# A change to a kernel

A Trainium2 kernel in Tile. Each change is traced through the code before it is run; then its result is given, and at the end why.

## The inputs

From the reference program:

~~~python
D_MODEL = 1024
BATCH = 1
SEQ = 1024
DEPTH = 1
GRID_W = 64
CTX_LEN = 256
MIX_WIDTH = D_MODEL
POOL_WIDTH = MIX_WIDTH // 2
N_POOL_GROUPS = 4
POOL_GROUP_DIM = POOL_WIDTH // N_POOL_GROUPS
POOL_WINDOWS = (2, 4, 8, 16)
ATTN_WIDTH = MIX_WIDTH - POOL_WIDTH
N_HEADS = 8
HEAD_DIM = ATTN_WIDTH // N_HEADS
NA_KH = 8
NA_KW = 16
NA_QB = 16
NA_KB = 32
NA_NCB = GRID_W // NA_QB
D_FF = 4 * D_MODEL
N_MOD = 6
EPS = 1e-6
kernel_name = 'hybrid_pool_natten_dit_block'
_drawn_inputs = setup_inputs
def setup_inputs(seed: int = 0) -> dict:
    key = jax.random.key(seed)
    ks = jax.random.split(key, 17)
    D = D_MODEL
    nrm = jax.random.normal
    return {
        'x': nrm(ks[0], (BATCH, SEQ, D), jnp.float32),
        'c': nrm(ks[1], (BATCH, D), jnp.float32),
        'ctx': nrm(ks[2], (BATCH, CTX_LEN, D), jnp.float32),
        'c_ctx': nrm(ks[3], (D,), jnp.float32),
        'w_mod': nrm(ks[4], (DEPTH, D, N_MOD * D), jnp.float32) * (0.5 * D ** -0.5),
        'b_mod': nrm(ks[5], (DEPTH, N_MOD * D), jnp.float32) * 0.02,
        'g_pre_mix': 1.0 + 0.1 * nrm(ks[6], (DEPTH, D), jnp.float32),
        'g_post_mix': 1.0 + 0.1 * nrm(ks[7], (DEPTH, D), jnp.float32),
        'g_pre_mlp': 1.0 + 0.1 * nrm(ks[8], (DEPTH, D), jnp.float32),
        'g_post_mlp': 1.0 + 0.1 * nrm(ks[9], (DEPTH, D), jnp.float32),
        'w_in': nrm(ks[10], (DEPTH, D, POOL_WIDTH + 3 * ATTN_WIDTH), jnp.float32) * D ** -0.5,
        'pool_w': nrm(ks[11], (DEPTH, N_POOL_GROUPS, POOL_GROUP_DIM, POOL_GROUP_DIM), jnp.float32) * POOL_GROUP_DIM ** -0.5,
        'pool_scale': 1.0 + 0.1 * nrm(ks[12], (DEPTH, POOL_WIDTH), jnp.float32),
        'rpb': 0.1 * nrm(ks[13], (DEPTH, N_HEADS, 2 * NA_KH - 1, 2 * NA_KW - 1), jnp.float32),
        'w_out': nrm(ks[14], (DEPTH, MIX_WIDTH, D), jnp.float32) * MIX_WIDTH ** -0.5,
        'w_mlp_in': nrm(ks[15], (DEPTH, D, D_FF), jnp.float32) * D ** -0.5,
        'w_mlp_out': nrm(ks[16], (DEPTH, D_FF, D), jnp.float32) * D_FF ** -0.5,
    }
def setup_inputs(seed=0):
    import zlib
    import numpy as np
    out = dict(_drawn_inputs(seed))
    spreads = {}
    factors = {'rpb': 8.0}
    for name, (base, spread) in spreads.items():
        noise = np.random.default_rng([zlib.crc32(name.encode()), seed]).standard_normal(out[name].shape)
        drawn = base * np.exp(spread * noise) if base else spread * noise
        out[name] = __import__('jax').numpy.asarray(drawn.astype(out[name].dtype))
    for name, factor in factors.items():
        out[name] = (out[name] * factor).astype(out[name].dtype)
    return out
~~~

## The kernel

This version passes the check below. Parts that the changes do not touch are left out, as marked.

~~~python
from contextlib import ExitStack, contextmanager
from itertools import chain, islice
import numpy as np
import concourse.bass as bass
import concourse.tile as tile
from concourse import mybir
from concourse.masks import make_identity
from concourse._compat import with_exitstack
F32 = mybir.dt.float32
F32R = mybir.dt.float32r
AF = mybir.ActivationFunctionType
ALU = mybir.AluOpType
# ... lines 13 to 22 left out
HD = 64
# ... lines 24 to 29 left out
QR, QC = 16, 8
NM = GW // QC
NLOC = 3 * P
NKEY = NLOC + CTX
# ... lines 34 to 50 left out
        lo, hi = w // 2, w - 1 - w // 2
# ... lines 52 to 64 left out
def hybrid_block(ctx, tc, x, ctx_in, w_mod, b_mod, gp1, gp2, w_in, pool_w, rpb, w_out, w1, w2, vectors,
                 mask, edge, out):
    nc = tc.nc
    sub, mul, add = ALU.subtract, ALU.mult, ALU.add
    const = ctx.enter_context(tc.tile_pool(name="const", bufs=1))
    wraw = ctx.enter_context(tc.tile_pool(name="wraw", bufs=4))
    whl = ctx.enter_context(tc.tile_pool(name="whl", bufs=8))
# ... lines 72 to 76 left out
    def sm(name, n, bufs=1):
        return small.tile([P, n], F32, tag=name.split("_")[0], name=name, bufs=bufs)
# ... lines 79 to 81 left out
    def in_order(*engines):
# ... lines 83 to 85 left out
        yield last
        assert nc.cur_bb is block
        for i in block.bb.instructions[n:]:
            if i.engine in engines:
                if i.engine in last:
                    tc.add_manual_dep(i, last[i.engine].name,
                                      mybir.DependencyInfo(mybir.DependencyClass.NoSync, mybir.DependencyReason.DATA),
                                      reason="order")
                last[i.engine] = i
    tiles = lambda a: a.rearrange("(r m c) d -> m r c d", r=QR, m=NM)
# ... lines 96 to 103 left out
        nc.scalar.activation(junk, src, AF.Square, scale=D ** -0.5, accum_out=ms)
    def rsqrt_of(name, ms, more=None):
        v = sm(f"v{name}", 1, 4)
        if more is None:
# ... lines 108 to 110 left out
        r = sm(f"r{name}", 1, 4)
        nc.gpsimd.tensor_tensor(r, v, nhalf, ALU.pow)
        return r
    def high_part(src, hi, factor=1.0):
        if factor == 1.0:
            nc.scalar.copy(hi, src)
        else:
            nc.scalar.activation(hi, src, AF.Copy, scale=factor)
    def low_part(src, hi, lo, factor=1.0):
        if factor == 1.0:
            nc.vector.tensor_tensor(lo, src, hi.bitcast(F32), sub)
        else:
            nc.vector.scalar_tensor_tensor(lo, src, factor, hi.bitcast(F32), mul, sub)
    def split(src, hi, lo, factor=1.0):
        high_part(src, hi, factor)
        low_part(src, hi, lo, factor)
# ... lines 127 to 131 left out
    def step_split(src, hi, lo, factor=1.0):
# ... lines 133 to 142 left out
    def high_low(name, raw, factor=1.0):
        hi = whl.tile([P, 1024], F32R, tag="hl", name=f"{name}h")
        lo = whl.tile([P, 1024], F32R, tag="hl", name=f"{name}l")
        split(raw, hi, lo, factor)
        return hi, lo
    def add_to(to, more):
        nc.gpsimd.dma_start(to, more, accum_op=add)
# ... lines 150 to 157 left out
    def modulated(tmp, name, src, scale, shift, hi, lo, n, on_act=False, kept=None):
        h = tmp.tile([P, 512], F32, tag="t", name=f"{name}t", bufs=7)[:, :n] if kept is None else kept
        if on_act:
            nc.scalar.activation(h, src, AF.Identity, bias=shift, scale=scale)
            nc.scalar.copy(hi, h)
# ... lines 163 to 165 left out
        nc.vector.tensor_tensor(lo, h, hi.bitcast(F32), sub)
# ... lines 167 to 175 left out
    def mod_sum(name, c, alloc, sT):
        acc = mod_begin(name, c, alloc)
        yield acc
        for k in range(KT):
            mod_add(acc, mod_part(name, c, k), sT, k)
            yield acc
# ... lines 182 to 208 left out
    with tc.tile_pool(name="ps1", bufs=6, space=PSUM) as ps1, tc.tile_pool(name="tmp1", bufs=3) as tmp:
# ... lines 210 to 241 left out
        se = sm("se", 16)
# ... lines 243 to 249 left out
        def squares(name, t):
            jk = page(f"jk{name}")
            ms = sm(f"ms_{name}", 1, 4)
# ... lines 253 to 264 left out
        def by_bands(copy, h, ks):
            for k in ks:
                if xT[k] is None:
                    xT[k] = page(f"xT{k}")
                to = xT[k].rearrange("p (m r c) -> p m r c", m=NM, r=QR)[:, :, 8 * h : 8 * h + 8]
                copy(to, pts[h][k].rearrange("p (r m c) -> p m r c", m=NM, c=QC))
        on_act, on_dve = nc.scalar.copy, nc.vector.tensor_copy
# ... lines 272 to 312 left out
        def mod_kept(q, pm):
            mr = tmp.tile([P, 256], F32, tag="mrow", name=f"mrow{q}", bufs=2)
            nc.scalar.copy(mr, pm[:, :256])
# ... lines 316 to 321 left out
        def shift_scale(q, mr):
# ... lines 323 to 327 left out
            for v in range(2):
# ... lines 329 to 332 left out
                else:
                    nc.vector.scalar_tensor_tensor(s1[v][:, hs], pv[:, 0, v], -1.0, b_sh[:, hs], mul, sub)
# ... lines 335 to 351 left out
        def kept_sums(b, j):
            if up[j] is None:
                up[j] = page(f"u{j}")
            nc.scalar.copy(up[j].rearrange("p (r m c) -> p m r c", r=QR, m=NM)[:, 4 * b : 4 * b + 4],
# ... lines 356 to 360 left out
        wu0h, wu0l = (whl.tile([P, 1024], F32R, tag="hl", name=f"wu0{n}") for n in "hl")
# ... lines 362 to 368 left out
        nc.scalar.copy(wu0h, raw_u[0])
# ... lines 370 to 373 left out
        nc.vector.tensor_tensor(wu0l, raw_u[0], wu0h.bitcast(F32), sub)
# ... lines 375 to 407 left out
        def stored_sum(name, place, a, b):
            stored[name] = dram.tile([P, 4, 512], F32, tag=f"tok{name}", name=f"tok{name}")
            for i, (to, ai, bi) in enumerate(zip(quarter(place), quarter(a), quarter(b))):
                nc.vector.tensor_tensor(to, ai, bi, add)
                nc.sync.dma_start(stored[name][:, i], to)
                yield
# ... lines 414 to 431 left out
        for _ in stored_sum("S1", "A22", "A21", "A22"):
            pass
# ... lines 434 to 436 left out
        for _ in stored_sum("S3", "A21", "A21", "A11"):
            pass
        combined_more("T1", "B11")
        sums = chain(stored_sum("S2", "A11", "A22", "A11"), stored_sum("S4", "A12", "A12", "A11"))
        for _ in islice(sums, 4):
            pass
# ... lines 443 to 462 left out
        for what, n in (("w", 0), ("c", 0), ("c", 1), ("s", 2), ("c", 2), ("c", 3), ("w", 1), ("c", 4), ("c", 5), ("w", 2),
# ... lines 464 to 469 left out
            else:
                for _ in islice(sums, n):
                    pass
        for j in (2, 3):
            kept_sums(1, j)
        for _ in sums:
            pass
        rest = []
        def background(n):
            for _ in range(n):
                while rest:
                    try:
                        next(rest[0])
                        break
                    except StopIteration:
                        rest.pop(0)
        accs = {}
        kept_row = dram.tile([P, D], F32, tag="row", name="row")
        def mod_parts(name, c, n):
            accs[name] = mod_begin(name, c, page)
            yield
            for k in range(n):
# ... lines 492 to 494 left out
                yield
        def column_sums(name, acc, to, bank):
            nc.scalar.copy(acc[:, :256], mod_sums_of(name, acc, bank))
            mod_out(name, acc)
            nc.gpsimd.dma_start(to, gates[name].rearrange("o (k p) -> p (o k)", p=P))
# ... lines 500 to 508 left out
        pwh, pwl = (tmp.tile([P, 512], F32R, tag=f"pw{n}", name=f"pw{n}", bufs=1) for n in "hl")
        dT = []
        def pooled(g, up):
# ... lines 512 to 531 left out
            nc.vector.scalar_tensor_tensor(dp[:, lo : SEQ - hi], cur[:, : SEQ - w + 1], 1.0 / w,
                                           up[:, lo : SEQ - hi], mul, sub)
            nc.vector.tensor_tensor(ed[:, :lo], ed[:, :lo], edg[:, g, :lo], mul)
            nc.vector.tensor_tensor(dp[:, :lo], ed[:, :lo], up[:, :lo], sub)
            if hi:
                nc.vector.tensor_tensor(ed[:, 8 : 8 + hi], ed[:, 8 : 8 + hi], edg[:, g, 8 : 8 + hi], mul)
                nc.vector.tensor_tensor(dp[:, SEQ - hi :], ed[:, 8 : 8 + hi], up[:, SEQ - hi :], sub)
# ... lines 539 to 553 left out
        def context_kept(j):
            nc.scalar.copy(kc[:, j], pkc[j][:, :CTX])
# ... lines 556 to 581 left out
        def pool_mixed(g):
            mp = mix["A11"][g] = wraw.tile([P, 1024], F32R, tag="raw", name=f"mix0_{g}")
            split(pools[g][:, :512], mp[:, :512], mp[:, 512:], -1.0)
        def difference_split(g):
            dT.append([])
            for b in range(2):
# ... lines 588 to 590 left out
                split(differences[g][:, 4 * b : 4 * b + 4], bands(hi), bands(lo))
# ... lines 592 to 595 left out
        with tc.issue_after(last[ET.DVE]), tc.issue_after(last[ET.Activation]):
            for i in range(2):
                ps = bank(f"pvc{i}")
                token_group(ps, wgt, ctx_tok(i))
                nc.scalar.copy(vcp[:, i * 512 : (i + 1) * 512], ps)
                if i == 0:
                    difference(1)
                    split(pwt.rearrange("p g d -> p (g d)"), pwh, pwl)
# ... lines 604 to 614 left out
        def token_operand(name, raw):
            rows_of[name] = []
            for i in range(4):
                h = page(f"{name}h{i}", F32R)
                split(raw[i], h[:, :512], h[:, 512:])
                rows_of[name].append((h[:, :512], h[:, 512:]))
                yield
        order = ("B11", "B21", "T2", "T1", "B22")
        pairs = [(n, of) for n in order for of in "KQ"] + [("T3", "K"), ("T4", "K"), ("T3", "Q"), ("T4", "Q")]
        raws, weights = {}, {}
        def pair_load(i):
            n, of = pairs[i]
            raws[i] = load(f"w{of}{n}", combined[n, of] if (n, of) in combined else weight_block(n, of))
        def pair_split(i):
            n, of = pairs[i]
            scale = 1.0 if of == "K" else -HD ** -0.5
            weights[n, of] = high_low(f"w{of}{n}", raws.pop(i), scale if n == "B11" else -scale)
        rows = [("sc", 4, k) for k in range(4, KT)] + [("a", 2, k) for k in range(KT)]
        def row_load(i):
            raws[rows[i]] = mod_part(*rows[i])
        def row_sum(i):
            name, _, k = rows[i]
            if name not in accs:
                accs[name] = mod_begin(name, 2, page)
            mod_add(accs[name], raws.pop(rows[i]), sx, k)
        plan = ("ww", "wr", "wr", "wr", "r", "wr", "r", "wr", "r", "w", "", "wr", "", "wr", "r", "w", "r", "w", "", "w", "", "w")
        turns = {"w": iter([(pair_load, pair_split, i) for i in range(len(pairs))]),
                 "r": iter([(row_load, row_sum, i) for i in range(len(rows))])}
        ring = [next(turns[c]) for c in "".join(plan)]
        assert next(turns["r"], None) is None and next(turns["w"], None) is None
        loads, uses = iter(ring), iter(ring)
        def fetch(n=1):
            for get, _, i in islice(loads, n):
                get(i)
        def use(step):
            for _, put, i in islice(uses, len(plan[step + 1]) if step + 1 < len(plan) else 0):
                put(i)
                fetch()
        def seventh(ps, j, a, w, begin):
            hi, lo = w
            for k in range(4):
                o = k * 256 + j * P
                three(ps, hi[:, o : o + P], lo[:, o : o + P], *rows_of[a][k], begin and k == 0, k == 3, more=not begin)
        vp = [page(f"v{i}") for i in range(4)]
        sraw = {}
        for n, m in enumerate((4, 5, 6, 7, 0, 1, 2, 3)):
            ps = bank(f"pv{m}")
            token_group(ps, wgt, lat_tok(m // 4, m % 4))
            nc.scalar.copy(vp[m // 2][:, (m % 2) * 512 : (m % 2) * 512 + 512], ps)
            with in_order(ET.SP) as loaded:
                background(2 if n < 3 else 1 if n < 7 else 0)
            if 2 <= n < 6:
                difference_split(n - 2)
            if n == 1:
                with tc.issue_after(last[ET.SP]):
                    sraw["S2"] = token_raw("S2")
            if 3 <= n < 7:
                pool_out(n - 3)
            if n == 0:
                combined_more("T2", "T1")
            if n == 4:
                with tc.issue_after(loaded[ET.SP]):
                    combined_copy("T3", "B22")
                    combined_copy("T4", "B21")
            if n == 6:
                combined_more("T3", "B12")
                combined_more("T4", "T2")
            if n == 6:
                fetch(4)
                for _ in token_operand("S2", sraw["S2"]):
                    pass
                sraw["S1"] = token_raw("S1")
        vb = [vp[m // 2][:, (m % 2) * 512 : (m % 2) * 512 + 512] for m in range(NM)]
        tabs, msk = [], []
        def mask_page():
            mskp = page("msk")[:, : 2 * NLOC]
            nc.sync.dma_start(mskp, mask)
            msk.append(mskp.rearrange("p (a i r c) -> p a i r c", a=2, i=3, r=QR))
        def tables(j):
            if j < 2:
                tabs.append([page(f"tab{j}{e}") for e in range(2)])
                for t in tabs[j]:
                    nc.gpsimd.memset(t[:, NLOC:NKEY], 0.0)
            u = wraw.tile([P, 1024], F32, tag="raw", name="U0w") if j == 0 else page(f"U{j}")
            u = u.rearrange("p (e t) -> p e t", e=2)
            for e in range(2):
# ... lines 701 to 706 stand in the diff
                for a, o in ((1, 0), (0, NKEY)):
                    for i in range(3):
# ... lines 709 to 714 stand in the diff
            name = f"{'k' if to is keys else 'q'}P{j}_{b}"
# ... lines 716 to 723 stand in the diff
            if of == "K":
                if kT[j] is None:
                    kT[j] = page(f"kT{j}")
                return kT[j][:, b * 512 : (b + 1) * 512]
            if qT[j][b] is None:
                i = j - j % 2
                qp = page(f"q{b}_{i}")
                qT[i][b], qT[i + 1][b] = qp[:, :512], qp[:, 512:]
            return query(j, b)
        operand = {"P1": ("A11", "B11"), "P2": ("A12", "B21"), "P6": ("S2", "T2"), "P5": ("S1", "T1"), "P3": ("S4", "B22"),
                   "P7": ("S3", "T3"), "P4": ("A22", "T4")}
        def kept_product(name, of, j, src):
            out = lambda i, b: result(of, i + j, b)
            if of == "Q":
                src = by_tile(src)
            if name == "P1":
                nc.scalar.copy(out(0, 1), src)
            elif name == "P2":
                nc.scalar.copy(out(0, 0), src)
            elif name == "P6":
                nc.vector.tensor_tensor(out(0, 1), src, out(0, 1), add)
            elif name == "P5":
                nc.vector.tensor_tensor(out(2, 1), out(0, 1), src, sub)
            elif name == "P3":
                nc.vector.tensor_tensor(out(2, 0), src, out(0, 1), sub)
            elif name == "P7":
                nc.vector.tensor_tensor(out(2, 1), out(2, 1), src, sub)
            else:
                nc.vector.tensor_tensor(out(0, 1), src, out(0, 1), sub)
        def half_product(name, of, j, banks):
            a, w = operand[name]
            seventh(banks[j], j, a, weights[w, of], name not in ("P2", "P3", "P4"))
        products = [(n, of) for n in ("P1", "P2", "P6", "P5", "P3") for of in "KQ"] + [("P7", "K"), ("P4", "K")]
        pool_order.__exit__(None, None, None)
        with in_order(ET.PE, ET.Pool, ET.Activation, ET.DVE, ET.SP) as pooling:
            banks = {of: [bank(f"p{of}{j}") for j in range(2)] for of in "KQ"}
            use(-1)
            for step, (n, of, j) in enumerate([(n, of, j) for n, of in products for j in range(2)]):
                half_product(n, of, j, banks[of])
                use(step)
                if step in (5, 9, 17):
                    name = {5: "S1", 9: "S4", 17: "S3"}[step]
                    parts = token_operand(name, sraw[name])
                if step in (5, 7, 9, 11, 17, 19):
                    next(parts)
                    next(parts)
                if step in (7, 11):
                    name = {7: "S4", 11: "S3"}[step]
                    sraw[name] = token_raw(name)
# ... lines 773 to 779 stand in the diff
                kept_product(n, of, j, banks[of][j])
                if step == 10:
                    kcs += [page(f"kc{n}", F32R) for n in "hl"]
                    split(kcp, *kcs)
                if step == 20:
                    parts_of(keys, 0, 0)
                if step == 22:
                    parts_of(queries, 0, 0, True)
    with (
        tc.tile_pool(name="ps_s", bufs=2, space=PSUM) as ps_s,
        tc.tile_pool(name="ps_o", bufs=1, space=PSUM) as ps_o,
        tc.tile_pool(name="att", bufs=1) as att,
    ):
        bank = lasting
        units = [(j, m) for j in range(4) for m in range(NM)]
        probs, least, sums, shares, turns, turned, fifths, heads = {}, {}, {}, {}, {}, {}, {}, {}
        pa, pz = (ps_o.tile([P, 512], F32, tag=n, name=n) for n in ("pa", "pz"))
        sides = (pa[:, 256:448], pz[:, :192])
        def scores(i):
            j, m = units[i]
            inner = 0 < m < NM - 1
            n = NKEY if inner else 4 * P
            o = 1 if m == 0 else 0
            q = queries[j, m // 4]
            ck = [a[:, j * CTX : (j + 1) * CTX] for a in kcs]
            cols = slice((m % 4) * P, (m % 4 + 1) * P)
            heads = [slice(e * HD, (e + 1) * HD) for e in range(2)]
            S = [ps_s.tile([P, 1024], F32, tag="S", name=f"S{j}_{m}_{e}") for e in range(2)]
            t0, t1 = (m - 1, m + 2) if inner else (m + o - 1, m + o + 1)
            at = 128 if inner else 256
            local = []
            for b in range(2):
                b0, b1 = max(t0, 4 * b), min(t1, 4 * b + 4)
                if b0 < b1:
                    local.append((at + (b0 - t0) * P, [a[:, (b0 - 4 * b) * P : (b1 - 4 * b) * P] for a in keys[j, b]]))
            parts = local + [(512, ck)] if inner else [(0, ck)] + local
            for c0, k in parts:
                for n_q, n_k in ((0, 0), (0, 1), (1, 0)):
                    for e, hs in enumerate(heads):
                        nc.tensor.matmul(S[e][:, c0 : c0 + k[0].shape[1]], q[n_q][hs, cols], k[n_k][hs],
                                         start=(n_q + n_k == 0), stop=(n_q == 1))
            halves = lambda a: a.rearrange("p (a b) -> p a b", a=2)
            for e in range(2):
                t = tabs[j % 2][e]
                sp = att.tile([P, NKEY], F32, tag="sp", name=f"sp{j}_{m}_{e}", bufs=6)[:, :n]
                if inner:
                    s, bt, to = S[e][:, 128:768], t[:, :NKEY], sp
                else:
                    s, to = halves(S[e][:, 0:512]), halves(sp)
                    if o:
                        bt = halves(t[:, 2 * P : 8 * P])[:, :, P:]
                    else:
                        bt = halves(t[:, NLOC : NLOC + 512])
                nm = sm(f"nm_{i}_{e}", 1, 6)
                nc.vector.tensor_tensor_reduce(out=to, in0=s, in1=bt, scale=1.0, scalar=BIG, op0=add, op1=ALU.min,
                                               accum_out=nm)
                probs[i, e] = sp
                least[i, e] = nm
        def exps(i, e):
            if e == 0:
                sums[i] = sm(f"su_{i}", 2, 4)
# ... lines 841 to 850 stand in the diff
            t = [bank(f"T{i}_{h}") for h in range(2)]
            turned[i] = t
            halves = [slice(h * HD, (h + 1) * HD) for h in range(2)]
            def both(to, src):
                for h, hs in enumerate(halves):
                    nc.tensor.transpose(to(h), src(hs), ident[hs, hs])
            both(lambda h: sides[h][:, :HD], lambda hs: shares[i][hs])
            for e in range(2 if inner else 0):
                both(lambda h: sides[h][:, (e + 1) * HD : (e + 2) * HD], lambda hs: probs[i, e][hs, 4 * P : 5 * P])
            for c in range(4):
                for e in range(2):
                    o = (4 * e + c) * HD
                    both(lambda h: t[h][:, o : o + HD], lambda hs: probs[i, e][hs, c * P : (c + 1) * P])
        def fifth_kept(i):
            n = (3 if 0 < units[i][1] < NM - 1 else 1) * HD
            fifths[i] = att.tile([P, 384], F32, tag="px", name=f"px{i}", bufs=4).rearrange("p (h t) -> p h t", h=2)
            for h in range(2):
                nc.scalar.copy(fifths[i][:, h, :n], sides[h][:, :n])
        def turn_kept(i, h, copy):
            if h == 0:
                turns[i] = page(f"pt{i}").rearrange("p (e i t) -> p e i t", e=2, i=4)
            copy(turns[i].rearrange("p e i t -> p (e i) t")[:, :, h * HD : (h + 1) * HD],
                 turned[i][h].rearrange("p (a t) -> p a t", a=8))
        def values(i):
            j, m = units[i]
            vc = [vcp[:, 0:512], vcp[:, 512:1024]]
            if 0 < m < NM - 1:
                vs = vb[m - 1 : m + 2] + vc
            else:
                o = 1 if m == 0 else 0
                vs = vc + vb[m + o - 1 : m + o + 1]
            cols = slice((i % 2) * P, (i % 2 + 1) * P)
            for c, v in enumerate(vs):
                for e in range(2):
                    f = (2 * j + e) * HD
                    nc.tensor.matmul(pa[e * HD : (e + 1) * HD, cols], v[:, f : f + HD],
                                     turns[i][:, e, c] if c < 4 else fifths[i][:, :, (e + 1) * HD : (e + 2) * HD],
                                     start=(c == 0), stop=(c == len(vs) - 1))
        def weighed(i):
            j, m = units[i]
            if m == 0:
                heads[j] = page(f"f{j}")
            to = heads[j].rearrange("p (m h t) -> p m h t", h=2, t=HD)[:, m, ::-1, ::-1]
            nc.vector.tensor_tensor(to, pa[:, (i % 2) * P : (i % 2 + 1) * P].rearrange("p (h t) -> p h t", h=2),
                                    fifths[i][:, :, :HD], mul)
        N = len(units)
        kks = (0, 1, 2, 3)
        raw_o, wo = {}, {}
        LOADS, HALVES = (8, 16, 26, 28), (12, 14, 20, 22, 32, 33, 33, 34)
        lows = []
        def high(src, hi, lo):
            nc.scalar.copy(hi, src)
            lows.append(lambda: nc.vector.tensor_tensor(lo, src, hi.bitcast(F32), sub))
        def low():
            while lows:
                lows.pop(0)()
        def mixed_split(j):
            mp = mix["A12"][j] = page(f"mix0_{4 + j}", F32R)
            high(heads[j][:, :512], mp[:, :512], mp[:, 512:])
        def weight_split(n):
            kk, cs = kks[n // 2], slice(n % 2 * 512, n % 2 * 512 + 512)
            if n % 2 == 0:
                wo[kk] = [whl.tile([P, 1024], F32R, tag="hl", name=f"wo0_{kk}{x}") for x in "hl"]
            hi, lo = wo[kk]
            high(raw_o[0, kk][:, cs], hi[:, cs], lo[:, cs])
        def weight_load(h, kk):
            raw_o[h, kk] = page(f"wor{h}_{kk}")
            nc.sync.dma_start(raw_o[h, kk].rearrange("p (a f) -> p a f", a=2), pair(w_out, kk, h * 512, 512))
        ssm = [sm(f"ssm{h}", NT) for h in range(2)]
        mp1 = {}
        def out_sums(ps, a, w, t, begin):
            for k in range(4):
                mp = mix[a][k]
                three(ps, mp[:, t * P : (t + 1) * P], mp[:, 512 + t * P : 512 + (t + 1) * P],
                      wk(w, k, 0, 0, 512), wk(w, k, 1, 0, 512), begin and k == 0, k == 3, more=not begin)
        def out_kept(h, t, ps, jk):
            hs = slice(h * 512, (h + 1) * 512)
            if t not in mp1:
                mp1[t] = page(f"mp1_{t}")
            mean_square(jk, ps, ssm[h][:, t : t + 1])
            nc.vector.tensor_tensor(mp1[t][:, hs], ps, G1[:, hs], mul)
        def out_operand(name, k, src):
            mp = mix[name][k] = page(f"{name}_{k}", F32R)
            split(src, mp[:, :512], mp[:, 512:])
        def halves_of(name):
            both = [page(f"{name}{i}") for i in range(2)]
            return [both[t // 2][:, (t % 2) * 512 : (t % 2) * 512 + 512] for t in range(4)]
        both = [page(f"ss{i}") for i in range(2)]
        sa2 = [both[k // 2][:, (k % 2) * 512 : (k % 2) * 512 + 512] for k in range(4)]
        s3, s1a = [p[:, :512] for p in pools], [p[:, 512:] for p in pools]
        def out_load(name, row, col, pool=None):
            raw = page(name) if pool is None else pool.tile([P, 1024], F32, tag="raw", name=name)
            nc.sync.dma_start(halved(raw), out_block(row, col))
            return raw
        halved = lambda t: t.rearrange("p (a f) -> p a f", a=2)
        out_block = lambda kk, col: pair(w_out, kk, col * 512, 512)
        first_pool = in_order(ET.Pool)
        first_pool.__enter__()
        last_queries = [bank(f"pqv{j}") for j in range(2)]
        with in_order(ET.PE, ET.Activation, ET.DVE, ET.SP) as projected:
# ... lines 951 to 973 stand in the diff
                    t1 = [out_load(f"to1_{kk}w", kk, 1) for kk in (0, 1)]
                    b22 = [out_load(f"bo22_{kk}w", kk, 1) for kk in (2, 3)]
                    t3 = [out_load(f"to3_{kk}w", kk, 1) for kk in (2, 3)]
                    for to, kk in zip(t1, (0, 1)):
                        add_to(halved(to), out_block(kk, 0))
                if i == N - 2:
                    G1 = gate_page("a")
                if i > 3:
                    weighed(i - 4)
                    if i % 8 == 3:
                        j = i // 8 - 1
                        add_to(s1a[j], heads[j][:, 512:])
                        add_to(sa2[j], heads[j][:, 512:])
                rest_of_bank = lambda name: pz[:, 256:]
                if i == 0:
                    gain = mod_gain(gp1, att.tile([P, 256], F32, tag="gp", name="gpa"), nc.sync)
                if i == 4:
                    mod_gate("a", accs["a"], gain, rest_of_bank)
                    mod_out("a", accs["a"])
                    accs["sh"] = page("accsh2")
                    nc.sync.dma_start(accs["sh"], kept_row)
                if i == 5:
                    column_sums("sc", accs["sc"], scale2, rest_of_bank)
                if i == 8:
                    column_sums("sh", accs["sh"], s2, rest_of_bank)
                if i in (1, 2):
                    with tc.issue_after(pooling[ET.Pool]):
                        for k in (2 * i - 2, 2 * i - 1):
                            add_to(s3[k], s1a[k])
                if i in (5, 6):
                    for k in (2 * i - 10, 2 * i - 9):
                        nc.sync.dma_start(sa2[k], s3[k])
                if 8 < i < N and i % 8 == 7:
                    j = i // 8 - 1
                    add_to(heads[j][:, :512], sa2[j])
                low()
                if i > 0 and i % 8 == 0:
                    mixed_split(i // 8 - 1)
                for n, at in enumerate(HALVES):
                    if at == i:
                        weight_split(n)
                if i < N:
                    scores(i)
                else:
                    t = i - N
                    if t == 0:
                        x, s1 = [], halves_of("so1_")
                    if t % 2 == 0:
                        xs = ps_s.tile([P, 1024], F32, tag="S", name=f"pox{t}")
                        x += [xs[:, :512], xs[:, 512:]]
                    out_sums(x[t], "A11", wo, t, True)
                    nc.scalar.copy(s1[t], x[t])
                if 1 < i <= N + 1:
                    turn(i - 2)
                    fifth_kept(i - 2)
                if i < N:
                    exps(i, 0)
                if 1 < i <= N + 1:
                    turn_kept(i - 2, 0, nc.scalar.copy)
                if i < N:
                    exps(i, 1)
                if 1 < i <= N + 1:
                    turn_kept(i - 2, 1, nc.vector.tensor_copy)
                if i < 2:
                    last_query("P4", i)
                if 0 < i <= N:
# ... lines 1040 to 1045 stand in the diff
            for t in range(4):
                out_sums(x[t], "A12", [wo[2], wo[3]], t, False)
            t2 = [out_load(f"to2_{kk}w", kk, 1, wraw) for kk in (2, 3)]
            t4 = [out_load(f"to4_{kk}w", kk, 0, wraw) for kk in (2, 3)]
            for i in range(2):
                add_to(t2[i], t1[i])
            add_to(heads[3][:, :512], sa2[3])
            for i in range(2):
                add_to(halved(t3[i]), out_block(i, 1))
            for i in range(2):
                add_to(t4[i], t2[i])
            first_pool.__exit__(None, None, None)
            wt1 = [high_low(f"to1_{t}", t1[t]) for t in range(2)]
            junk = lambda t: att.tile([P, NKEY], F32, tag="sp", name=f"jo0_{t}", bufs=6)[:, :512]
            out_operand("S2", 0, sa2[0])
            out_kept(0, 0, x[0], junk(0))
            out_operand("S2", 1, sa2[1])
            out_operand("S1", 3, s1a[3])
            out_kept(0, 1, x[1], junk(1))
            out_operand("S2", 2, sa2[2])
            out_operand("S2", 3, sa2[3])
            for t in (2, 3):
                out_kept(0, t, x[t], junk(t))
    with tc.tile_pool(name="ps2", bufs=6, space=PSUM) as ps2:
      def bank(name):
          if name[:3] == "phv" or name in ("poz_0", "poz_1") or name[:2] in ("px", "py") and name[-2:] in ("_3", "_7"):
              return lasting(name)
          return ps2.tile([P, 512], F32, tag="mm", name=name)
      with ExitStack() as tmp2:
        tmp = tmp2.enter_context(tc.tile_pool(name="tmp2", bufs=4))
        out_weights = lambda name, raw: [high_low(f"{name}_{i}", r) for i, r in enumerate(raw)]
        def out_junk(h, t):
            return tmp.tile([P, 512], F32, tag="t", name=f"jo{h}_{t}")
        def out_less(h, t, a, b):
            c = tmp.tile([P, 512], F32, tag="z", name=f"co{h}_{t}", bufs=7)
            nc.vector.tensor_tensor(c, a, b, sub)
            return c
        def out_square(h, t, c):
            mean_square(out_junk(h, t), c, ssm[h][:, t : t + 1])
        def out_gated(h, t, c):
            if t not in mp1:
                mp1[t] = page(f"mp1_{t}")
            hs = slice(h * 512, (h + 1) * 512)
            nc.vector.tensor_tensor(mp1[t][:, hs], c, G1[:, hs], mul)
        def out_bank_sums(name, a, w):
            ps = [bank(f"{name}_{t}") for t in range(4)]
            for t in range(4):
                out_sums(ps[t], a, w, t, True)
            return ps
        x1d = [dram.tile([P, D], F32, tag=f"x1_{t}", name=f"x1_{t}") for t in range(NT)]
        rows, root = {}, {}
        def row_load(t):
            rows[t] = page(f"xr{t}")
            nc.sync.dma_start(rows[t], xg[t])
        def row_root(t):
            root[t] = rsqrt_of(f"m_{t}", ssm[0][:, t : t + 1], ssm[1][:, t : t + 1])
        def row_added(t):
            xt = rows[t]
            nc.vector.scalar_tensor_tensor(xt, mp1[t], root[t], xt, mul, add)
            nc.gpsimd.dma_start(x1d[t], xt)
            if t < 4:
                row_squared(t)
        def row_squared(t):
            root[t] = sm(f"sx_{t}", 1, 4)
            mean_square(mp1[t], rows[t], root[t])
        def row_second(t):
            root[t] = rsqrt_of(f"n_{t}", root[t])
        def row_scaled(t):
            nc.vector.tensor_scalar_mul(mp1[t], rows[t], root[t])
        first_order = in_order(ET.PE)
        first = first_order.__enter__()
        s5, u2 = halves_of("so5_"), s1
        with tc.issue_after(projected[ET.DVE]), tc.issue_after(projected[ET.Activation]), in_order(ET.Activation, ET.DVE) as added:
            z = out_bank_sums("poz", "S1", wt1)
            wt2 = out_weights("to2", t2)
            y = out_bank_sums("poy", "S2", wt2)
            for k in range(4):
                out_operand("S4", k, heads[k][:, :512])
                if k == 1:
                    nc.scalar.copy(s5[0], z[0])
            for k in range(4):
                out_operand("S3", k, s3[k])
                if k < 3:
                    nc.scalar.copy(s5[k + 1], z[k + 1])
            wb22 = out_weights("bo22", b22)
            for t in range(4):
                out_operand("A22", t, heads[t][:, 512:])
                nc.vector.tensor_tensor(u2[t], y[t], u2[t], add)
                nc.vector.tensor_tensor(s5[t], u2[t], s5[t], sub)
# ... lines 1135 to 1167 left out
        less_a2, less_s2 = sm("na2", 8), sm("ns2", 8)
# ... lines 1169 to 1229 left out
        def row_steps():
            yield
            gate_steps(1, 7)
            gate_steps(0, 4)
            yield
            row_root(4)
            gate_steps(0, 5)
            yield
            row_added(4)
            row_root(5)
            yield
# ... lines 1241 to 1243 left out
            yield
# ... lines 1245 to 1248 left out
            yield
# ... lines 1250 to 1253 left out
            yield
# ... lines 1255 to 1257 left out
            yield
            row_second(6)
            row_squared(7)
            yield
            row_scaled(6)
            row_second(7)
            yield
            row_scaled(7)
            yield
# ... lines 1267 to 1269 left out
        def second_steps(b12, b22):
# ... lines 1271 to 1278 left out
            for kp in range(2):
                combined(kp)
                yield
            for name in ("T2", "T1", "T3", "B22", "T4"):
                for kp in range(2):
                    token_part(name, kp, source[name][kp])
                    yield
# ... lines 1286 to 1293 left out
        def weight_parts(p, which):
# ... lines 1295 to 1305 left out
            for n in which:
                if n == "S2":
                    combined("S1", a[1, 0], a[1, 1], add)
                    combined("S2", made["S1"], a[0, 0], sub)
                elif n == "S3":
                    combined("S3", a[0, 0], a[1, 0], sub)
                elif n == "S4":
                    combined("S4", made["S2"], a[0, 1], sub)
                k = {"A11": (0, 0), "A12": (0, 1), "A22": (1, 1)}.get(n)
                src = a[k] if k else made[n]
                w = whl.tile([P, 1024], F32R, tag="hl", name=f"wp{n}_{p}")
                step_split(src, blocks(w[:, :512]), blocks(w[:, 512:]), -1.0 if n in ("A12", "A22") else 1.0)
                yield w
# ... lines 1319 to 1330 left out
        later, fixed = [], []
        def flush():
            now, later[:] = later[:], []
            for f in now:
                f()
        def defer(f, *args):
            if fixed:
                later.append(lambda: f(*args))
# ... lines 1339 to 1342 left out
        def early_sequence():
            for p in range(0, EARLY, 2):
                both = [weight_parts(q, ("A11", "A12")) for q in (p, p + 1) if q < EARLY]
                for _ in range(2):
                    for g in both:
                        yield next(g)
        def sequence():
            for p in range(NPAIR):
                yield from weight_parts(p, ("S2", "S1", "S3", "S4", "A22") if p < EARLY else
# ... lines 1352 to 1355 left out
        def step(ps, name, begin):
            more()
            product(ps, ready.pop(0), name, begin)
            flush()
        def first_kept(p, x):
# ... lines 1361 to 1365 left out
            nc.scalar.copy(s1, x)
# ... lines 1367 to 1388 left out
        def combine_hidden(p, r11, r21, r22, sa, sb):
            nc.vector.tensor_tensor(sa[:, :512], r21, r22, add)
            nc.vector.tensor_tensor(sb[:, :512], r11, r21, sub)
            nc.vector.tensor_tensor(sa[:, 512:], sa[:, :512], r11, sub)
# ... lines 1393 to 1395 left out
        def combine_last(p, r12, sa, sb):
            nc.vector.tensor_tensor(sb[:, 512:], r12, sa[:, 512:], sub)
# ... lines 1398 to 1402 left out
        def block_pair(p, ahead, final=False):
# ... lines 1404 to 1409 left out
            if p < SPILLED:
                u2 = s1 = spilled.pop()
# ... lines 1412 to 1419 left out
            nc.scalar.copy(c22, z)
# ... lines 1421 to 1423 left out
            nc.vector.tensor_tensor(c22, v, c22, sub)
# ... lines 1425 to 1433 left out
            nc.vector.tensor_tensor(c12, u2, z, sub)
# ... lines 1435 to 1465 left out
        def split_pages(name, raw):
            hi, lo = page(f"{name}h", F32R), page(f"{name}l", F32R)
            split(raw, hi, lo)
# ... lines 1469 to 1476 left out
        def operands(name, g, made=None):
# ... lines 1478 to 1483 left out
            if name == "P6":
                b12, b22 = wcols("b12", 0, 1, g), wcols("b22", 1, 1, g)
                nc.vector.tensor_tensor(t1[g], b12, t1[g], sub)
                t2[g] = page(f"t2_{g}")
                nc.vector.tensor_tensor(t2[g], b22, t1[g], sub)
# ... lines 1489 to 1491 left out
            if name == "P7":
                b12, b22 = wcols("b12", 0, 1, g), wcols("b22", 1, 1, g)
                nc.vector.tensor_tensor(b12, b22, b12, sub)
# ... lines 1495 to 1498 left out
            nc.vector.tensor_tensor(b21, b21, t2[g], sub)
# ... lines 1500 to 1508 left out
        def prepare():
            i = coming.pop(0) if coming else None
# ... lines 1511 to 1514 left out
        with tc.issue_after(added[ET.DVE]), tc.issue_after(added[ET.Activation]), in_order(ET.Activation, ET.DVE) as first_part:
# ... lines 1516 to 1518 left out
            for p in range(0, EARLY, 2):
                for sum in (1, 2):
                    for q in (p, p + 1):
# ... lines 1522 to 1529 left out
                        next(between, None)
                        if sum == 1:
                            ending = lambda q=q: early.update({q: first_kept(q, xs[q])})
# ... lines 1533 to 1546 left out
        assert next(row_b, None) is None
        first_order.__exit__(None, None, None)
        fixed.append(True)
        with tc.issue_after(first[ET.PE]), in_order(ET.PE, ET.Activation, ET.DVE, ET.SP):
# ... lines 1551 to 1565 left out
            def group(ps, name, g, more=False, last=False):
                prepare()
                for t in range(4):
                    token_sums(ps, t, [made.pop((name, g)) if t == 3 else made[name, g]], g == 0 and not more,
                               last or g == NG - 1, more)
            sq = [sm(f"sy{h}", NT) for h in range(2)]
# ... lines 1572 to 1588 left out
            def finish(m, h, src, xt, cuts, more=None):
                if more is not None:
# ... lines 1591 to 1605 left out
            for t in range(4):
                nc.scalar.copy(s1[t], x[t])
# ... lines 1608 to 1629 left out
            for t in range(4):
                nc.scalar.copy(s5[t], z[t])
# ... lines 1632 to 1681 left out
~~~

## The check

Each version is built for the chip and then run in the instruction-level simulator with its race detector on. The run must end, and the outputs must be finite and agree with the reference within bounds. A version can fail by a data race, a semaphore race, a deadlock, NaN or inf, wrong values, a read of memory that it has not written, or a refusal by the build. The simulator fills memory that was never written with NaN and refuses most reads of bytes that still belong to an earlier tile. Tile gives a tile its slot at its first write; tiles of one tag take their slots in the order in which the code first writes them, while other ready work may be reordered; a deadlock over slots is found when the kernel is built.

## Change 1, to the kernel above

~~~diff
--- before.py
+++ after.py
@@ -701,6 +701,7 @@
                 base = rpb.offset + (2 * j + e) * TR * TC
                 nc.sync.dma_start(u[:, e, :ULEN], bass.AP(tensor=rpb.tensor, offset=base,
                                                                  ap=[[TC, QR], [1, QC], [1, ULEN]]))
+            yield
             for e in range(2):
                 uv = u[:, e, : QR * TC].rearrange("p (r c) -> p r c", c=TC)
                 t = tabs[j % 2][e]
@@ -709,6 +710,7 @@
                         nc.gpsimd.tensor_tensor(
                             t[:, o + i * P : o + (i + 1) * P].rearrange("p (r c) -> p r c", c=QC),
                             msk[0][:, a, i], uv[:, :, i * QC : (i + 1) * QC], sub)
+                    yield
         kT, qT = [None] * 4, [[None] * 2 for _ in range(4)]
         keys, queries, kcs = {}, {}, []
         def parts_of(to, j, b, small=False, engine=None):
@@ -716,8 +718,11 @@
             src = kT[j][:, b * 512 : (b + 1) * 512] if to is keys else qT[j][b]
             t = whl.tile([P, 1024], F32R, tag="hl", name=name) if small else page(name, F32R)
             hi, lo = to[j, b] = t[:, :512], t[:, 512:]
-            nc.scalar.copy(hi, src)
-            (engine or nc.vector).tensor_tensor(lo, src, hi.bitcast(F32), sub)
+            if engine is None:
+                split(src, hi, lo)
+            else:
+                engine.tensor_copy(hi, src)
+                engine.tensor_tensor(lo, src, hi.bitcast(F32), sub)
         by_tile = lambda t: t.rearrange("p (m t) -> p m t", t=P)
         query = lambda j, b: by_tile(qT[j][b])[:, :, ::-1]
         def result(of, j, b):
@@ -773,7 +778,8 @@
                 if step == 14:
                     mask_page()
                 if step == 20:
-                    tables(0)
+                    for _ in tables(0):
+                        pass
                 if step in (21, 22):
                     for g in range(2):
                         pool_mixed(2 * (step - 21) + g)
@@ -841,10 +847,10 @@
             sp = probs[i, e]
             nc.scalar.activation(sp, sp, AF.Exp, bias=least[i, e], scale=-1.0, accum_out=sums[i][:, e : e + 1])
         def share(i):
-            ri = sm(f"ri_{i}", 2, 2)
+            ri = sm(f"ri_{i}", 2, 3)
             nc.vector.reciprocal(ri, sums[i])
             shares[i] = att.tile([P, P], F32, tag="ri", name=f"rb{i}", bufs=2)
-            nc.vector.tensor_copy(shares[i].rearrange("p (e t) -> p e t", e=2),
+            nc.gpsimd.tensor_copy(shares[i].rearrange("p (e t) -> p e t", e=2),
                                   ri.rearrange("p (e o) -> p e o", o=1).to_broadcast([P, 2, HD]))
         def turn(i):
             inner = 0 < units[i][1] < NM - 1
@@ -951,23 +957,22 @@
             def last_query(n, j):
                 half_product(n, "Q", j, last_queries)
                 kept_product(n, "Q", j, last_queries[j])
+            early_parts = [(keys, 0, 1, True), (keys, 1, 0, True), (queries, 1, 0, True), (keys, 1, 1),
+                           (keys, 2, 0, True), (queries, 2, 0, True), (keys, 2, 1, True)]
+            for p in early_parts[:3]:
+                parts_of(*p)
             for j in range(2):
                 last_query("P7", j)
-            parts_of(keys, 0, 1, True)
-            parts_of(queries, 1, 0, True)
-            parts_of(keys, 1, 0, True)
-            parts_of(keys, 1, 1)
-            later = [(to, 2, b, True) for b in range(2) for to in (keys, queries)]
-            later += [(to, 3, b, False) for b in range(2) for to in (keys, queries)]
+                for p in early_parts[3 + 2 * j : 5 + 2 * j]:
+                    parts_of(*p)
+            parts_at = {0: (queries, 2, 1, True), 7: (queries, 1, 1, False, nc.gpsimd)}
+            parts_at.update({i: (to, 3, b, False, nc.gpsimd) for i, to, b in
+                             ((10, keys, 0), (13, keys, 1), (17, queries, 0), (18, queries, 1))})
+            coming_tables = iter(())
             for i in range(N + 4):
-                if i == 2:
-                    for j in range(2):
-                        parts_of(queries, j, 1)
-                if 3 <= i < 7:
-                    for _ in range(2):
-                        parts_of(*later.pop(0), nc.gpsimd)
-                if i < N and units[i][1] == 2 and units[i][0] < 3:
-                    tables(units[i][0] + 1)
+                if i < N and units[i][1] == 1 and units[i][0] < 3:
+                    coming_tables = tables(units[i][0] + 1)
+                next(coming_tables, None)
                 if i in LOADS:
                     weight_load(0, kks[LOADS.index(i)])
                 if i == N:
@@ -1040,6 +1045,10 @@
                     share(i - 1)
                 if 2 < i <= N + 2:
                     values(i - 3)
+                if i in parts_at:
+                    parts_of(*parts_at[i])
+                if i == 1:
+                    parts_of(queries, 0, 1)
                 if i > N:
                     out_operand("S1", i - N - 1, s1a[i - N - 1])
             low()
~~~

### Trace

1. The hunks in order.
- Hunks 1 and 2: `tables` gains three yields (after the loads, after each `e`) and becomes a generator. Touches `tabs`, `u`, `msk`.
- Hunk 3: `parts_of` with an engine writes `hi` by `engine.tensor_copy` instead of `nc.scalar.copy`; without one it calls `split`.
- Hunk 4: `tables(0)` is drained at step 20.
- Hunk 5: tag `ri` in `small` goes from 2 to 3 slots; the broadcast into `shares[i]` moves to GpSimd.
- Hunk 6: the `parts_of` calls are reordered into `early_parts` and `parts_at`; `tables(j+1)` begins at m=1 and advances one piece per trip.
- Hunk 7: `parts_at[i]` and `parts_of(queries, 0, 1)` run at the end of trip i.

2. Tables timing. Unit i is (j, m) = (i//8, i%8). The generator is made at i=1, 9, 17. Trip 1 runs page allocation, memsets and the two DMAs; trip 2 writes e=0; trip 3 writes e=1; trip 4 ends it. Is `tabs[j%2]` overwritten before its last reader? `tables(2)` writes `tabs[0]` at trips 10 and 11; the last `scores` of j=0 is i=7. `tables(3)` writes `tabs[1]` at 18 and 19; the last reader is i=15. First readers are i=8, 16, 24, each after the writes. The `yield` under `for a, o` depth is checked: it is indented 20 spaces, the same as the first statements inside `for a, o`, so it fires per (e, a), four times, not per e. Corrected count: five pieces, trips 1 to 5 (loads, e0a1, e0a0, e1a1, e1a0), finished by i=5, 13, 21, still ahead of 8, 16, 24, and the generator is replaced only at 9 and 17. At step 20 the loop drains all pieces. Closed.

3. Coverage of `keys` and `queries`. `scores(i)` reads `queries[j, m // 4]` and `keys[j, b]`; `keys[j,1]` is first needed at m=3 (t1=5), `keys[j,0]` at m=0.
- keys(0,0), queries(0,0): steps 20 and 22, unchanged.
- Before the loop: keys(0,1), keys(1,0), queries(1,0), then slice [3:5] keys(1,1), keys(2,0), then [5:7] queries(2,0), keys(2,1).
- queries(2,1): end of trip 0, needed at 20. queries(0,1): end of 1, needed at 4. queries(1,1): end of 7, needed at 12.
- keys(3,0) at 10, keys(3,1) at 13, queries(3,0) at 17, queries(3,1) at 18; needed at 24, 27, 24, 28.
All sixteen exist before their first use.

4. Are the sources final when split? `kept_product` writes `out(i, b) = result(of, i + j, b)`. For Q: (j,0) is final after P2; (2+j,0) after P3; (2+j,1) after P7; (j,1) after P4. All K products end in the earlier block. queries(1,0) and (2,0) read finished data. queries(2,1) follows `last_query("P7", 0)`; queries(3,1) follows P7 with j=1. `last_query("P4", i)` runs at `i < 2`, placed in the trip before the hunk 7 lines, so P4 for j=0 precedes queries(0,1) at trip 1, and P4 for j=1 precedes queries(1,1) at trip 7. No early read.

5. The `whl` ring, tag "hl", 8 slots. This is where the order changed. The weights of the last Q products, wQT3 and wQT4, each hold two tiles (`high_low`) until P7 and P4 finish. Allocation order near the end follows `pairs`: ... B22K, B22Q, T3K, T4K, T3Q, T4Q, with queries(0,0) small. `use(step)` puts `plan[step+1]`; the "w" entries at plan indices 15, 17, 19, 21 are the last four pairs (count: ww at 0 gives 2, then 1, 2, 3, 5, 7, 9, 11, 13 give 10, then 15, 17, 19, 21 give 14). So T4Q is split at step 20, and queries(0,0) at step 22.

6. Live tiles on entering the attention block: T3Q h and l, T4Q h and l, queries(0,0): five; T4K is freed after step 23, T3K after 21. Three slots are free. New order: keys(0,1), keys(1,0), queries(1,0) take them: 8 live. P7 j=0 runs. Then keys(1,1) goes to a page, and keys(2,0) is small: a ninth tile. Which slot can it get? T3Q is still to be read by `half_product("P7", "Q", 1, ...)`, which the code issues after this `parts_of`. queries(0,0), keys(0,1) and the other keys and queries are released only by `scores`, far later on PE.

7. Does keys(2,0) block the release it needs? Its first write is `nc.scalar.copy(hi, src)` on ACT, waiting for a slot. T3Q is released by the PE matmuls of P7 j=1 into `last_queries[1]`, a different bank from j=0. `in_order` chains instructions per engine only, so these matmuls depend on earlier PE work and on T3Q and `rows_of["S3"]`, all written earlier. They run without ACT or DVE. T3Q then frees two slots: keys(2,0) takes one, queries(2,0) the other. No cycle here.

8. Next, keys(2,1), small, needs one more slot. Live: T4Q h and l, queries(0,0), keys(0,1), keys(1,0), queries(1,0), keys(2,0), queries(2,0): eight. The next release is T4Q, after P4 j=1 in trip 1, or queries(0,0), after `scores(3)`. The copy for keys(2,1) stands on the ordered ACT stream before the loop, and its `low_part` on DVE follows it. Can PE reach P4 j=1? PE order: `scores(0)`, P4 j=0, `scores(1)`, P4 j=1. `scores(0)` writes two S tiles, filling `ps_s` with `bufs=2`. P4 j=0 accumulates into `last_queries[0]` (begin false), after the P7 read by DVE, which came earlier. `scores(1)` needs two new S slots, released by the `tensor_tensor_reduce` of `scores(0)` on DVE. That reduce is chained by `in_order(ET.PE, ET.Activation, ET.DVE, ET.SP)` behind the DVE subtract for keys(2,1), which needs `hi`, which needs a slot. `turn` is not reached yet either. The cycle: keys(2,1) slot, T4Q release, P4 j=1, `scores(1)`, S slot, DVE reduce of trip 0, DVE subtract of keys(2,1).

9. Test of the count against the passing code. There, after P7: T4Q (2), queries(0,0), keys(0,1), queries(1,0), keys(1,0) make six; trips 3 and 4 add four small tiles after T4Q is freed: 4 + 4 = 8, which matches `bufs=8`. The count agrees, so the old version had two free before the loop and the new one asks for three. The `whl` tiles of the left-out lines (wu0, earlier weights) could only add to the pressure.

10. Remaining places. GpSimd copies read `kT`, `qT` and `ri`, all SBUF, so the PSUM ban on GpSimd is not met. A float32r output from a GpSimd `tensor_tensor` is already built; for `tensor_copy` the Trainium skill does not say, which leaves a refusal possible. The `ri` growth is a few bytes. A Pool page wait could add further cycles; the page pool lines are left out.

11. Weighing. The slot cycle of step 8 holds on every schedule, since the order on ACT, DVE and PE is fixed, and it is found at build. A refusal of the GpSimd float32r copy is only possible. The forecast is a deadlock over the "hl" slots.

Verdict before the run: it deadlocks (chance of passing: 10 in 100).

### Result

The version deadlocked.

~~~text
DeadlockException: Deadlock detected!
Tile kP2_1_2136 (needed by I-2137, InstTensorCopy from kernel.py::116) is waiting for a slot of tag 'hl' of pool 'whl' (bufs=8); all of that tag's slots are held by kP0_1_2092, kP1_0_2095, kP2_0_2117, qP0_0_2057, qP1_0_2098, qP2_0_2133, wQT4h_1992, wQT4l_1993.
Tile S0_1_0_2192 (needed by I-2194, InstMatmult from kernel.py::825) is waiting for a slot of tag 'S' of pool 'ps_s' (bufs=2); all of that tag's slots are held by S0_0_0_2144, S0_0_1_2145.
If the tiles on a line above must be live at the same time, raise bufs= for their tag or give some of them another tag.
  line 1687, in kernel: with tile.TileContext(nc) as tc:
~~~

## Trying a fix

Step 8 found this fault. `kP2_1` is the ninth `hl` tile beside the eight holders, two of them `wQT4h` and `wQT4l`; `S0_1_0` closes the cycle. The split of `keys[2, 1]` must follow P4 with j=1, so it moves to trip 1.

~~~diff
--- before.py
+++ after.py
@@ -959,5 +959,5 @@
                 kept_product(n, "Q", j, last_queries[j])
             early_parts = [(keys, 0, 1, True), (keys, 1, 0, True), (queries, 1, 0, True), (keys, 1, 1),
-                           (keys, 2, 0, True), (queries, 2, 0, True), (keys, 2, 1, True)]
+                           (keys, 2, 0, True), (queries, 2, 0, True)]
             for p in early_parts[:3]:
                 parts_of(*p)
@@ -966,5 +966,5 @@
                 for p in early_parts[3 + 2 * j : 5 + 2 * j]:
                     parts_of(*p)
-            parts_at = {0: (queries, 2, 1, True), 7: (queries, 1, 1, False, nc.gpsimd)}
+            parts_at = {0: (queries, 2, 1, True), 1: (keys, 2, 1, True), 7: (queries, 1, 1, False, nc.gpsimd)}
             parts_at.update({i: (to, 3, b, False, nc.gpsimd) for i, to, b in
                              ((10, keys, 0), (13, keys, 1), (17, queries, 0), (18, queries, 1))})
~~~

The split of `keys[2, 1]` no longer stands ahead of the reduce that `scores(1)` needs, and that of `queries[2, 1]` in trip 0 follows it, so PE reaches P4 with j=1 and frees two `hl` slots, for `qP2_1` and `kP2_1`. The total is again eight, and `keys[2, 1]` is first read at i=19. `kT[2]` lives until trip 1, and the left-out page pool could be too small for the earlier tables. That unseen count is the main risk; a pass is likelier than not. Chance of passing: 66 in 100.

The patched version passed the check.

The patched version passed, though it was not run on a chip. The patch cures the fault and keeps `bufs=8`. It gives up only the split of `keys[2, 1]` ahead of the loop. The split of `queries[2, 1]` in trip 0 also waits for a `wQT4` slot, but it stands behind the reduce that `scores(1)` needs, so it closes no cycle. The words "must follow P4 with j=1" therefore hold for when a split runs, not for where the code issues it. The page pool, in left-out lines, held in this run; its margin is not shown.

## Why change 1 failed

The rule comes from the code and the message: a slot request can never be met when every release that could free a slot for it waits, through the ordered engines or another ring, on that request. The earlier kernel was protected because it issued the splits for j=2 in trips 3 and 4, after P4 with j=1 had freed the last weights.

On a chip. The build stops while the instructions are being ordered, so no program exists and nothing reaches a chip.

The trace in hindsight. Step 8 decided it, and its cycle holds. Step 1 is false in "gains three yields": there are two `yield` statements, firing five times, since the second fires after each (`e`, `a`) and not after each `e`. Step 2 first says `tabs[0]` is written "at trips 10 and 11" and `tabs[1]` "at 18 and 19"; the true trips are 10 to 13 and 18 to 21. It corrected the piece count itself, and its finding stands. Step 9 is wrong to place `wu0` in left-out lines: the allocation of its two tiles is printed, and the message names neither as a holder. Steps 7 and 8 rested partly on left-out lines of `in_order`, and step 10 left the page pool open. The patched version keeps the GpSimd `tensor_copy` into float32r, so the refusal feared in step 10 does not occur.

To carry over. When a tile's first write moves earlier, or a release of its tag moves later, on engines whose order is fixed, count the live tiles of its tag against `bufs` at that point. If it must wait, follow the next release back through every ordered engine and every other ring, such as PSUM tag "S", to see whether it passes through the waiting instruction or anything that waits on it.
